# A change to a kernel

A Trainium2 kernel in Tile. Each change is traced through the code before it is run; then its result is given, and at the end why.

## The inputs

From the reference program:

~~~python
D_MODEL = 1024
BATCH = 1
SEQ = 256
DEPTH = 2
N_MIXERS = 2
PLE_DIM = 256
FFN_HIDDEN = ((8 * D_MODEL // 3 + 255) // 256) * 256
DA_HEADS = 8
DA_HEAD_DIM = D_MODEL // (2 * DA_HEADS)
Q_BLOCK = 128
NA_HEADS = 16
NA_HEAD_DIM = D_MODEL // NA_HEADS
GRID_W = 64
NA_KR = 8
NA_KC = 16
NORM_EPS = 1e-6
SUBLN_EPS = 1e-5
DEPTH_2 = 1
N_META = 16
D_MIX = D_MODEL
HEAD_DIM = 64
D_ATTN = D_MIX // 2
N_ATTN_HEADS = D_ATTN // HEAD_DIM
D_CONV = D_MIX - D_ATTN
N_CONV_GROUPS = D_CONV // HEAD_DIM
CONV_WIDTH = 3
D_FF = 4 * D_MODEL
EPS = 1e-5
NEG_INF = -1e30
D_IN_PROJ = 3 * D_ATTN + N_ATTN_HEADS + 3 * D_CONV
_drawn_inputs = setup_inputs
def setup_inputs(seed=0):
    out = dict(first_inputs(seed))
    for name, value in second_inputs(seed + 1).items():
        if name != "x":
            out[name + "_2"] = value
    return out
def setup_inputs(seed=0):
    import zlib
    import numpy as np
    out = dict(_drawn_inputs(seed))
    spreads = {}
    factors = {'norm_ple': 4.416,
     'da_lambda_k1': 8.0,
     'da_lambda_q2': 8.0,
     'out_norm_g_2': 3.834,
     'norm_mlp_g_2': 3.586,
     'final_norm_g_2': 2.697}
    for name, (base, spread) in spreads.items():
        noise = np.random.default_rng([zlib.crc32(name.encode()), seed]).standard_normal(out[name].shape)
        drawn = base * np.exp(spread * noise) if base else spread * noise
        out[name] = __import__('jax').numpy.asarray(drawn.astype(out[name].dtype))
    for name, factor in factors.items():
        out[name] = (out[name] * factor).astype(out[name].dtype)
    return out
~~~

## The kernel

This version passes the check below. Parts that the changes do not touch are left out, as marked.

~~~python
from contextlib import ExitStack
import concourse.bass as bass
import concourse.tile as tile
from concourse import mybir
from concourse._compat import with_exitstack
F32 = mybir.dt.float32
F32R = mybir.dt.float32r
AF = mybir.ActivationFunctionType
ALU = mybir.AluOpType
AX = mybir.AxisListType
PSUM = bass.MemoryType.PSUM
D = 1024
T = 256
NK = 8
FH = 2816
NFB = FH // 128
NMETA = 16
L2 = T + NMETA
NHALF = 313
RAWB = 8
HB = 6
LA = HB - 2
VEC = {}
def _vec_layout():
    o = 0
    for name, n in (
        ("nmix0", 8), ("nmix1", 8), ("nffn0", 8), ("nffn1", 8), ("nple0", 8), ("nple1", 8),
        ("nfin", 8), ("nmix2", 8), ("nmlp2", 8), ("nfin2", 8), ("subln", 1), ("bq", 8), ("bk", 8),
        ("ong", 8), ("cw", 12), ("bf", 1), ("lam", 4),
    ):
        VEC[name] = (o, n)
        o += n
    return o
NVEC = _vec_layout()
C_ID, C_DIST, C_MASK, C_IND, NCST = 0, 128, 640, 1184, 1186
class WeightStream:
    def __init__(self, nc, W, rawp, hp):
        self.nc, self.W, self.rawp, self.hp = nc, W, rawp, hp
        self.plan = []
        self.raw, self.parts = {}, {}
        self.ndma = self.nconv = 0
    def load_to(self, n):
        while self.ndma < min(n, NHALF):
            j = self.ndma
            t = self.rawp.tile([128, 1024], F32, tag="raw", name=f"raw{j}")
            self.nc.sync.dma_start(out=t, in_=self.W[j])
            self.raw[j] = t
            self.ndma += 1
    def conv_to(self, n):
        nc = self.nc
        while self.nconv < min(n, NHALF):
            j = self.nconv
            self.load_to(j + 1)
            raw = self.raw.pop(j)
            hi = self.hp.tile([128, 1024], F32R, tag="whi", name=f"whi{j}")
            lo = self.hp.tile([128, 1024], F32R, tag="wlo", name=f"wlo{j}")
            nc.scalar.copy(out=hi, in_=raw)
            nc.vector.tensor_tensor(out=lo, in0=raw, in1=hi.bitcast(F32), op=ALU.subtract)
            self.parts[j] = (hi, lo)
            self.nconv += 1
            self.load_to(self.nconv + RAWB)
    def take(self, src, n=1):
        i = len(self.plan)
        j, s = divmod(i, 8)
        assert s + n <= 8
        for q in range(n):
            name, layer, r, c = src
            self.plan.append((name, layer, r, c + 128 * q))
        self.conv_to(j + 1 + LA)
        for old in [q for q in self.parts if q < j]:
            del self.parts[old]
        hi, lo = self.parts[j]
        return hi[:, 128 * s:128 * (s + n)], lo[:, 128 * s:128 * (s + n)]
@with_exitstack
def tile_two_block_transformer(
    ctx: ExitStack,
    tc: tile.TileContext,
    W: bass.AP,
# ... lines 79 to 86 left out
):
    nc = tc.nc
    pe, act, dve, pool = nc.tensor, nc.scalar, nc.vector, nc.gpsimd
    rawp = ctx.enter_context(tc.tile_pool(name="rawp", bufs=RAWB))
    hp = ctx.enter_context(tc.tile_pool(name="hp", bufs=HB))
    cp = ctx.enter_context(tc.tile_pool(name="cp", bufs=1))
    xp = ctx.enter_context(tc.tile_pool(name="xp", bufs=2))
    tp = ctx.enter_context(tc.tile_pool(name="tp", bufs=3))
    mmp = ctx.enter_context(tc.tile_pool(name="mmp", bufs=5, space=PSUM))
    axp = ctx.enter_context(tc.tile_pool(name="axp", bufs=3, space=PSUM))
    ws = WeightStream(nc, W, rawp, hp)
    def mm_bank(name="mm"):
        return mmp.tile([128, 512], F32, tag="mm", name=name)
    def aux_bank(name="aux"):
        return axp.tile([128, 512], F32, tag="aux", name=name)
    def tmp(tag, n=T, dt=F32, bufs=None):
        return tp.tile([128, n], dt, tag=tag, name=tag, **({"bufs": bufs} if bufs else {}))
    ctx.enter_context(tc.manual_schedule())
    pin = cp.tile([128, 2, 2, T], F32, name="pin")
    nc.sync.dma_start(out=pin[:, 0], in_=pT[0])
    ws.load_to(2)
    vec = cp.tile([128, NVEC], F32, name="vec")
    nc.sync.dma_start(out=vec, in_=vecs)
    h = [cp.tile([128, T], F32, name=f"h{k}") for k in range(NK)]
    for k in range(NK):
        nc.sync.dma_start(out=h[k], in_=xT[k])
    cs = cp.tile([128, C_DIST], F32, name="cs")
    nc.sync.dma_start(out=cs, in_=cst[:, :C_DIST])
    ws.load_to(5)
    ind = cp.tile([128, 2], F32, name="ind")
    nc.sync.dma_start(out=ind, in_=cst[:, C_IND:C_IND + 2])
    nc.sync.dma_start(out=pin[:, 1], in_=pT[1])
    meta = cp.tile([128, NK, NMETA], F32, name="meta")
    nc.sync.dma_start(out=meta, in_=metaT)
    ws.load_to(RAWB)
    ident = cs[:, C_ID:C_ID + 128]
    ones = cp.tile([128, 128], F32, name="ones")
    dve.memset(ones, 1.0)
    onesn = cp.tile([128, 2], F32, name="onesn")
    dve.memset(onesn, 1.0 / D)
    mhalf = cp.tile([128, 8], F32, name="mhalf")
    pool.memset(mhalf, -0.5)
    def V(name, k=0):
        o, n = VEC[name]
        return vec[:, o + k:o + k + 1]
    def mm3(ps, w, x, start, stop):
        wh, wl = w
        xh, xl = x
        pe.matmul(out=ps, lhsT=wh, rhs=xh, start=start, stop=False)
        pe.matmul(out=ps, lhsT=wl, rhs=xh, start=False, stop=False)
        pe.matmul(out=ps, lhsT=wh, rhs=xl, start=False, stop=stop)
    def gemm_steps(nk, cols, src, rhs, evict, first=4, n=T):
        nm = len(cols)
        groups = [list(range(min(first, nm)))] + [[m] for m in range(first, nm)]
        for g in groups:
            banks = {m: mm_bank(f"mm{m}") for m in g}
            for k in range(nk):
                for m in g:
                    def step(k=k, m=m, banks=banks):
                        name, layer, c = src(cols[m])
                        mm3(banks[m][:, :n], ws.take((name, layer, 128 * k, c)), rhs(k),
                            k == 0, k == nk - 1)
                        if k == nk - 1:
                            evict(m, banks[m])
                    yield step
    def run(steps, hooks=None):
        for i, s in enumerate(steps):
            s()
            if hooks and i in hooks:
                hooks[i]()
    class Norm:
        def __init__(self, g, eps, last=False):
            self.g, self.eps = g, eps
            self.acc = tmp("acc", bufs=2)
            self.x = {}
            self.last = last
        def block(self, k):
            if not self.last:
                self.x[k] = split_scaled(h[k], V(self.g, k), f"x{k}")
            self.sumsq(k)
        def sumsq(self, k):
            if k == 0:
                act.activation(out=self.acc, in_=h[k], func=AF.Square)
            else:
                sq = tmp("sq", bufs=2)
                act.activation(out=sq, in_=h[k], func=AF.Square)
                dve.tensor_tensor(out=self.acc, in0=self.acc, in1=sq, op=ALU.add)
        def col(self):
            self.r = col_rstd(self.acc, self.eps)
            self.dg = diag(self.r)
        def bcast(self):
            ps = bcast_mm(self.dg)
            self.rb = cp.tile([128, T], F32, tag="rb", name="rb", bufs=2)
            act.copy(out=self.rb, in_=ps[:, :T])
            return ps
        def rhs(self, k):
            return self.x[k]
    def split_scaled(src, gcol, tag, n=T):
        xh = xp.tile([128, L2], F32R, tag=f"h{tag}", name=f"h{tag}")
        xl = xp.tile([128, L2], F32R, tag=f"l{tag}", name=f"l{tag}")
        split_into(xh[:, :n], xl[:, :n], src, gcol)
        return xh[:, :n], xl[:, :n]
    def split_into(xh, xl, src, gcol):
        act.activation(out=xh, in_=src, func=AF.Copy, scale=gcol)
        dve.scalar_tensor_tensor(out=xl, in0=src, scalar=gcol, in1=xh.bitcast(F32),
                                 op0=ALU.mult, op1=ALU.subtract)
    def col_ms(acc):
        ps = aux_bank("colps")
        for tb in range(2):
            pe.matmul(out=ps[:, 2 * tb:2 * tb + 2], lhsT=acc[:, 128 * tb:128 * tb + 128],
                      rhs=onesn, start=True, stop=True)
        return ps[:, 0:4:2]
    def rpow(m, n=2, tag="rc"):
        r = cp.tile([128, 8], F32, tag=tag, name=tag, bufs=4)
        pool.tensor_tensor(out=r[:, :n], in0=m[:, :n], in1=mhalf[:, :n], op=ALU.pow)
        return r
    def col_rstd(acc, eps):
        ms = col_ms(acc)
        m = cp.tile([128, 8], F32, tag="mc", name="mc", bufs=4)
        dve.tensor_scalar(out=m[:, :2], in0=ms, scalar1=eps, scalar2=None, op0=ALU.add)
        return rpow(m)
    def diag(r):
        dg = tmp("dg", bufs=2)
        for tb in range(2):
            dve.tensor_scalar(out=dg[:, 128 * tb:128 * tb + 128], in0=ident,
                              scalar1=r[:, tb:tb + 1], scalar2=None, op0=ALU.mult)
        return dg
    def bcast_mm(dg):
        ps = aux_bank("bps")
        for tb in range(2):
            s = slice(128 * tb, 128 * tb + 128)
            pe.matmul(out=ps[:, s], lhsT=ones, rhs=dg[:, s], start=True, stop=True)
        return ps
    def transpose(out, in_):
        k = in_.shape[0]
        pe.transpose(out=out, in_=in_, identity=ident[:k, :k])
    proj = [cp.tile([128, T], F32, name=f"proj{k}") for k in range(NK)]
    def ple_proj(i):
        ph = tp.tile([128, 2, T], F32R, tag="ph", name="ph", bufs=1)
        pl = tp.tile([128, 2, T], F32R, tag="pl", name="pl", bufs=1)
        act.copy(out=ph, in_=pin[:, i])
        dve.tensor_tensor(out=pl, in0=pin[:, i], in1=ph.bitcast(F32), op=ALU.subtract)
        def evict(m, ps):
            act.copy(out=proj[m], in_=ps[:, :T])
        run(gemm_steps(2, range(8), lambda c: ("ple_w_proj", i, 128 * c),
                       lambda k: (ph[:, k], pl[:, k]), evict, first=1))
    def ffn(i, nm, nxt):
        with ExitStack() as es:
            fp = es.enter_context(tc.tile_pool(name=f"ffn{i}", bufs=1))
# ... lines 236 to 238 left out
            def evict(m, ps):
                w, b = order[m]
                if w == "ffn_w_gate":
                    g1 = tmp("t1")
                    dve.tensor_tensor(out=g1, in0=ps[:, :T], in1=nm.rb, op=ALU.mult)
                    s = tmp("t2")
                    act.activation(out=s, in_=g1, func=AF.Silu)
                    st[b] = s
                else:
                    hd = tmp("t3")
                    dve.tensor_tensor(out=hd, in0=ps[:, :T], in1=st.pop(b), op=ALU.mult)
                    hh = fp.tile([128, T], F32R, name=f"hh{b}")
                    hl = fp.tile([128, T], F32R, name=f"hl{b}")
                    act.copy(out=hh, in_=hd)
                    dve.tensor_tensor(out=hl, in0=hd, in1=hh.bitcast(F32), op=ALU.subtract)
                    hid[b] = (hh, hl)
            run(gemm_steps(NK, order, lambda c: (c[0], i, 128 * c[1]), nm.rhs, evict),
                {9: nm.col, 19: nm.bcast})
            def evict2(m, ps):
                t = tmp("t1")
                dve.tensor_tensor(out=t, in0=ps[:, :T], in1=nm.rb, op=ALU.mult)
                dve.tensor_tensor(out=h[m], in0=h[m], in1=t, op=ALU.add)
                nxt.block(m)
            run(gemm_steps(NFB, range(NK), lambda c: ("ffn_w_down", i, 128 * c),
                           lambda k: hid[k], evict2))
    def ple(i, nm, nxt):
        def evict(m, ps):
            g1 = tmp("t1")
            dve.tensor_tensor(out=g1, in0=ps[:, :T], in1=nm.rb, op=ALU.mult)
            s = tmp("t2")
            act.activation(out=s, in_=g1, func=AF.Sigmoid)
            t = tmp("t3")
            dve.tensor_tensor(out=t, in0=s, in1=proj[m], op=ALU.mult)
            dve.tensor_tensor(out=h[m], in0=h[m], in1=t, op=ALU.add)
            nxt.block(m)
        run(gemm_steps(NK, range(NK), lambda c: ("ple_w_gate", i, 128 * c), nm.rhs, evict),
            {9: nm.col, 19: nm.bcast})
    def out_proj(name, layer, parts, nxt):
        def evict(m, ps):
            dve.tensor_tensor(out=h[m], in0=ps[:, :T], in1=h[m], op=ALU.add)
            nxt.block(m)
        return gemm_steps(NK, range(NK), lambda c: (name, layer, 128 * c),
                          lambda k: parts[k], evict)
    def take_n(it, n):
        for _ in range(n):
            s = next(it, None)
            if s is None:
                return
            s()
    def v_natural(name, nm, evict):
        banks = [[mm_bank(f"v{tb}{n}") for n in range(2)] for tb in range(2)]
        for k in range(NK):
            xh, xl = nm.rhs(k)
            for n in range(2):
                wh, wl = ws.take((name, 0, 128 * k, 2 * D + 512 * n), 4)
                for tb in range(2):
                    s = slice(128 * tb, 128 * tb + 128)
                    ps = banks[tb][n]
                    pe.matmul(out=ps, lhsT=xh[:, s], rhs=wh, start=(k == 0), stop=False)
                    pe.matmul(out=ps, lhsT=xh[:, s], rhs=wl, start=False, stop=False)
                    pe.matmul(out=ps, lhsT=xl[:, s], rhs=wh, start=False, stop=(k == NK - 1))
            if k == 2:
                nm.col()
# ... lines 302 to 306 left out
    def diff_attention(nm, nxt):
        with ExitStack() as es:
            ap = es.enter_context(tc.tile_pool(name="da", bufs=3))
            dist = ap.tile([128, 2, T], F32, name="dist", bufs=1)
# ... lines 311 to 313 left out
            lp = ap.tile([128, 2], F32, name="lp", bufs=1)
            dve.tensor_tensor(out=lp, in0=vec[:, o0:o0 + 2], in1=vec[:, o0 + 2:o0 + 4], op=ALU.mult)
            lps = aux_bank("lps")
            pe.matmul(out=lps[:, :2], lhsT=ones, rhs=lp, start=True, stop=True)
            le = ap.tile([128, 2], F32, name="le", bufs=1)
            act.activation(out=le, in_=lps[:, :2], func=AF.Exp)
            lam = ap.tile([128, 1], F32, name="lam", bufs=1)
            lam_init = 0.8 - 0.6 * 1.0
            dve.tensor_scalar(out=lam, in0=le[:, 0:1], scalar1=le[:, 1:2], scalar2=lam_init,
                              op0=ALU.subtract, op1=ALU.add)
            sub8 = ap.tile([128, 1], F32, name="sub8", bufs=1)
            dve.tensor_scalar(out=sub8, in0=V("subln"), scalar1=1.0 - lam_init, scalar2=None,
                              op0=ALU.mult)
            vt = [ap.tile([128, D], F32, name=f"v{tb}", bufs=1) for tb in range(2)]
            def evict_v(tb, n, ps):
                act.activation(out=vt[tb][:, 512 * n:512 * n + 512], in_=ps, func=AF.Copy,
                               scale=nm.r[:, tb:tb + 1])
            v_natural("da_w_qkv", nm, evict_v)
            rb8 = ap.tile([128, T], F32, name="rb8", bufs=1)
            act.mul(out=rb8, in_=nm.rb, mul=-0.125)
            S = {}
            def project(i):
                qt = ap.tile([128, T], F32, tag="q", name="q")
                kt = ap.tile([128, T], F32, tag="k", name="k")
                def evict(m, ps):
                    dve.tensor_tensor(out=(qt, kt)[m], in0=ps[:, :T], in1=(rb8, nm.rb)[m],
                                      op=ALU.mult)
                run(gemm_steps(NK, range(2), lambda c: ("da_w_qkv", 0, D * c + 128 * i), nm.rhs,
                               evict, first=1))
                S[i] = dict(q=qt, k=kt)
            def scores(i):
                s = S[i]
                bt = ap.tile([128, 2, T], F32, tag="bt", name="bt", bufs=2)
                act.mul(out=bt, in_=dist, mul=2.0 ** -(i + 1))
                mn = ap.tile([128, 4], F32, tag="mn", name="mn")
                sm = ap.tile([128, 4], F32, tag="sm", name="sm")
# ... lines 350 to 356 left out
                for qb in range(2):
                    e = ap.tile([128, 2, T], F32, tag="e", name="e", bufs=4)
# ... lines 359 to 368 left out
            def combine(i):
                s = S[i]
                rc = ap.tile([128, 4], F32, tag="rcp", name="rcp")
                dve.reciprocal(out=rc, in_=s["sm"])
                c1 = ap.tile([128, 2], F32, tag="c1", name="c1")
                dve.tensor_scalar(out=c1, in0=rc[:, 1:4:2], scalar1=lam, scalar2=None, op0=ALU.mult)
                s["a"] = []
                for qb in range(2):
                    e = s["e"][qb]
                    act.activation(out=e[:, 1], in_=e[:, 1], func=AF.Copy, scale=c1[:, qb:qb + 1])
                    a = ap.tile([128, T], F32, tag="a", name="a", bufs=4)
# ... lines 380 to 382 left out
            def trans(i):
                s = S[i]
                ps = aux_bank("T")
                for qb in range(2):
                    for kb in range(2):
                        transpose(ps[:, kb * T + 128 * qb:kb * T + 128 * qb + 128],
                                  s["a"][qb][:, 128 * kb:128 * kb + 128])
                aT = ap.tile([128, 2, T], F32, tag="aT", name="aT", bufs=2)
                act.copy(out=aT, in_=ps.rearrange("p (a b) -> p a b", a=2))
                s["aT"] = aT
            def av(i):
# ... lines 394 to 401 left out
                ss = ap.tile([128, 2], F32, tag="ss", name="ss")
# ... lines 403 to 407 left out
                m = ap.tile([128, 2], F32, tag="ms", name="ms")
# ... lines 409 to 411 left out
                on = ap.tile([128, T], F32, tag="on", name="on", bufs=2)
# ... lines 413 to 418 left out
            def outT_(i):
                s = S.pop(i)
                ps = aux_bank("oT")
                for qb in range(2):
                    sl = slice(128 * qb, 128 * qb + 128)
                    transpose(ps[:, sl], s["on"][:, sl])
                o[i] = split_scaled(ps[:, :T], sub8, f"x{i}")
            wo = out_proj("da_w_o", 0, o, nxt)
            H = 8
# ... lines 428 to 443 left out
    def nbr_attention(nm, nxt):
        with ExitStack() as es:
            ap = es.enter_context(tc.tile_pool(name="na", bufs=3))
            vt = [ap.tile([128, D], F32, name=f"v{tb}", bufs=1) for tb in range(2)]
            bv = ap.tile([128, D], F32, name="bv", bufs=1)
            nc.sync.dma_start(out=bv, in_=bvb)
            bias = {}
            def load_bias(hd):
                b = ap.tile([128, 2, T], F32, tag="nb", name="nb", bufs=4)
                nc.sync.dma_start(out=b, in_=nab[hd])
                bias[hd] = b
            for hd in range(2):
                load_bias(hd)
            bq8 = ap.tile([128, NK], F32, name="bq8", bufs=1)
# ... lines 458 to 460 left out
            def evict_v(tb, n, ps):
                sl = slice(512 * n, 512 * n + 512)
                dve.scalar_tensor_tensor(out=vt[tb][:, sl], in0=ps, scalar=nm.r[:, tb:tb + 1],
                                         in1=bv[:, sl], op0=ALU.mult, op1=ALU.add)
            v_natural("na_w_qkv", nm, evict_v)
            S = {}
            def project(j):
                qt = ap.tile([128, T], F32, tag="q", name="q")
                kt = ap.tile([128, T], F32, tag="k", name="k")
                def evict(m, ps):
                    t = tmp("t1")
                    dve.tensor_tensor(out=t, in0=ps[:, :T], in1=nm.rb, op=ALU.mult)
                    if m == 0:
                        act.activation(out=qt, in_=t, func=AF.Identity, scale=0.125,
                                       bias=bq8[:, j:j + 1])
                    else:
                        act.activation(out=kt, in_=t, func=AF.Identity, bias=V("bk", j))
# ... lines 478 to 483 left out
            def scores(j):
                s = S[j]
                mx = ap.tile([128, 4], F32, tag="mn", name="mx")
                nx = ap.tile([128, 4], F32, tag="nx", name="nx")
                sm = ap.tile([128, 4], F32, tag="sm", name="sm")
                rc = ap.tile([128, 4], F32, tag="rcp", name="rcp")
                for hh in range(2):
                    b = bias.pop(2 * j + hh)
                    ps = aux_bank("sc")
                    e = ap.tile([128, 2, T], F32, tag="e", name="e", bufs=4)
# ... lines 494 to 512 left out
            def combine(j):
                s = S[j]
                dve.reciprocal(out=s["rc"], in_=s["sm"])
                for hh in range(2):
                    e = s["e"][hh]
                    for qb in range(2):
                        c = 2 * hh + qb
                        dve.tensor_scalar(out=e[:, qb], in0=e[:, qb], scalar1=s["rc"][:, c:c + 1],
                                          scalar2=None, op0=ALU.mult)
            def trans(j):
                s = S[j]
                s["aT"] = {}
                for hh in range(2):
                    ps = aux_bank("T")
                    for qb in range(2):
                        for kb in range(2):
                            transpose(ps[:, kb * T + 128 * qb:kb * T + 128 * qb + 128],
                                      s["e"][hh][:, qb, 128 * kb:128 * kb + 128])
                    aT = ap.tile([128, 2, T], F32, tag="aT", name="aT", bufs=4)
                    act.copy(out=aT, in_=ps.rearrange("p (a b) -> p a b", a=2))
                    s["aT"][hh] = aT
            o = {}
            def av(j):
                s = S.pop(j)
                ps = aux_bank("av")
                for hh in range(2):
# ... lines 539 to 542 left out
                xh = xp.tile([128, L2], F32R, tag=f"hx{j}", name=f"hx{j}")
                xl = xp.tile([128, L2], F32R, tag=f"lx{j}", name=f"lx{j}")
                act.copy(out=xh[:, :T], in_=ps[:, :T])
                dve.tensor_tensor(out=xl[:, :T], in0=ps[:, :T], in1=xh[:, :T].bitcast(F32),
                                  op=ALU.subtract)
                o[j] = (xh[:, :T], xl[:, :T])
            wo = out_proj("na_w_o", 0, o, nxt)
            H = 8
            for i in range(H + 2):
                if i < H:
                    project(i)
                else:
                    take_n(wo, (12, 12)[i - H])
                if 0 <= i - 2 < H:
# ... lines 557 to 564 left out
    class Norm2(Norm):
        def __init__(self):
            super().__init__("nfin", 1e-6)
            self.acc2 = tmp("acc2", bufs=1)
            self.gg = cp.tile([128, NK], F32, name="gg")
            o1, o2 = VEC["nfin"][0], VEC["nmix2"][0]
            dve.tensor_tensor(out=self.gg, in0=vec[:, o1:o1 + NK], in1=vec[:, o2:o2 + NK],
                              op=ALU.mult)
            for k in range(NK):
                xh = xp.tile([128, L2], F32R, tag=f"hx{k}", name=f"hx{k}")
                xl = xp.tile([128, L2], F32R, tag=f"lx{k}", name=f"lx{k}")
                split_into(xh[:, :NMETA], xl[:, :NMETA], meta[:, k], V("nmix2", k))
                self.x[k] = (xh, xl)
            accm = tmp("accm", 128, bufs=1)
            dve.memset(accm, 0.0)
            mq = tmp("mq", 128, bufs=1)
            act.activation(out=mq, in_=meta.rearrange("p k t -> p (k t)"), func=AF.Square)
            dve.tensor_reduce(out=accm[:, :NMETA], in_=mq.rearrange("p (k t) -> p t k", k=NK),
                              axis=AX.X, op=ALU.add)
            ps = aux_bank("colm")
            pe.matmul(out=ps[:, :2], lhsT=accm, rhs=onesn, start=True, stop=True)
            m = cp.tile([128, 8], F32, tag="mc", name="mcm", bufs=4)
            dve.tensor_scalar(out=m[:, :1], in0=ps[:, 0:1], scalar1=1e-5, scalar2=None, op0=ALU.add)
            r = rpow(m, 1)
            dg = tmp("dg", bufs=2)
            dve.tensor_scalar(out=dg[:, :128], in0=ident, scalar1=r[:, 0:1], scalar2=None,
                              op0=ALU.mult)
            ps = aux_bank("bm")
            pe.matmul(out=ps[:, :128], lhsT=ones, rhs=dg[:, :128], start=True, stop=True)
            self.R = cp.tile([128, L2], F32, name="R")
            act.copy(out=self.R[:, :NMETA], in_=ps[:, :NMETA])
        def block(self, k):
            xh, xl = self.x[k]
            split_into(xh[:, NMETA:], xl[:, NMETA:], h[k], self.gg[:, k:k + 1])
            self.sumsq(k)
            sq = self.acc2 if k == 0 else tmp("sq", bufs=2)
            act.activation(out=sq, in_=h[k], func=AF.Square, scale=V("nfin", k))
            if k:
                dve.tensor_tensor(out=self.acc2, in0=self.acc2, in1=sq, op=ALU.add)
        def col(self):
            self.r = col_rstd(self.acc, self.eps)
            ms2 = col_ms(self.acc2)
            m = cp.tile([128, 8], F32, tag="mc", name="mc2", bufs=4)
            dve.tensor_tensor(out=m[:, :2], in0=ms2, in1=self.r[:, :2], op=ALU.mult)
            dve.tensor_tensor(out=m[:, :2], in0=m[:, :2], in1=self.r[:, :2], op=ALU.mult)
            dve.tensor_scalar(out=m[:, :2], in0=m[:, :2], scalar1=1e-5, scalar2=None, op0=ALU.add)
            r2 = rpow(m)
            dve.tensor_tensor(out=r2[:, :2], in0=r2[:, :2], in1=self.r[:, :2], op=ALU.mult)
            self.dg = diag(r2)
            self.dg1 = diag(self.r)
        def bcast(self):
            ps = bcast_mm(self.dg)
            act.copy(out=self.R[:, NMETA:], in_=ps[:, :T])
            ps = bcast_mm(self.dg1)
            self.rb = cp.tile([128, T], F32, tag="rb", name="rb1", bufs=2)
            act.copy(out=self.rb, in_=ps[:, :T])
    def mixer2(nm, nxt):
        with ExitStack() as es:
            ap = es.enter_context(tc.tile_pool(name="fa", bufs=2))
            mask = ap.tile([128, 2, L2], F32, name="mask", bufs=1)
            nc.sync.dma_start(out=mask, in_=cst[:, C_MASK:C_MASK + 2 * L2].rearrange(
                "p (a b) -> p a b", a=2))
            R8 = ap.tile([128, T], F32, name="R8", bufs=1)
            R2 = ap.tile([128, L2], F32, name="R2", bufs=1)
            cum = ap.tile([32, L2], F32, name="cum", bufs=1)
            cumq = ap.tile([128, 2, 8], F32, name="cumq", bufs=1)
            S = {j: {} for j in range(4)}
            o = {}
            QK = {"k": 512, "q": 0, "v": 1024, "f": 1536, "b": 1544, "c": 2056, "u": 2568}
            def after_bcast():
                nm.bcast()
                act.mul(out=R8, in_=nm.R[:, NMETA:], mul=-0.125)
                act.activation(out=R2, in_=nm.R, func=AF.Square)
            def gate(ps):
                def t(nm_):
                    return ap.tile([32, L2], F32, tag=nm_, name=nm_, bufs=1)
                z, e, w, w2, acc = t("fz"), t("fe"), t("fw"), t("fw2"), t("facc")
                dve.tensor_tensor(out=z, in0=ps[:32, :L2], in1=nm.R[:32], op=ALU.mult)
                dve.tensor_scalar(out=z, in0=z, scalar1=V("bf")[:32], scalar2=None, op0=ALU.add)
                dve.tensor_scalar(out=e, in0=z, scalar1=-1.0, scalar2=None, op0=ALU.mult)
                dve.tensor_tensor(out=e, in0=e, in1=z, op=ALU.min)
                act.activation(out=e, in_=e, func=AF.Exp)
                dve.tensor_scalar(out=w, in0=e, scalar1=2.0, scalar2=None, op0=ALU.add)
                dve.reciprocal(out=w, in_=w)
                dve.tensor_tensor(out=w, in0=w, in1=e, op=ALU.mult)
                dve.tensor_tensor(out=w2, in0=w, in1=w, op=ALU.mult)
                dve.tensor_scalar(out=acc, in0=w2, scalar1=1.0 / 15, scalar2=1.0 / 13,
                                  op0=ALU.mult, op1=ALU.add)
                for c in (11, 9, 7, 5, 3, 1):
                    dve.tensor_tensor(out=acc, in0=acc, in1=w2, op=ALU.mult)
                    dve.tensor_scalar(out=acc, in0=acc, scalar1=1.0 / c, scalar2=None, op0=ALU.add)
                dve.scalar_tensor_tensor(out=acc, in0=acc, scalar=2.0, in1=w, op0=ALU.mult,
                                         op1=ALU.mult)
                dve.scalar_tensor_tensor(out=acc, in0=z, scalar=0.0, in1=acc, op0=ALU.min,
                                         op1=ALU.subtract)
                dve.memset(w, 1.0)
                dve.tensor_tensor_scan(out=cum, data0=w, data1=acc, initial=0.0, op0=ALU.mult,
                                       op1=ALU.add)
            def cum_cols():
                ps = aux_bank("cq")
                for qb in range(2):
                    c0 = NMETA + 128 * qb
                    pe.transpose(out=ps[:, 32 * qb:32 * qb + 32], in_=cum[:, c0:c0 + 128],
                                 identity=ident[:32, :32])
                dve.tensor_copy(out=cumq, in_=ps[:, :64].rearrange("p (a b) -> p a b", a=2)[:, :, :8])
            def evict_qkv(what, j, ps):
# ... lines 671 to 673 left out
                elif what == "k":
                    s["k"] = ap.tile([128, L2], F32, tag="k", name="k")
                    dve.tensor_tensor(out=s["k"], in0=ps[:, :L2], in1=nm.R, op=ALU.mult)
                elif what == "q":
                    s["q"] = ap.tile([128, T], F32, tag="q", name="q")
                    dve.tensor_tensor(out=s["q"], in0=ps[:, NMETA:L2], in1=R8, op=ALU.mult)
                else:
                    s["vT"] = ap.tile([128, L2], F32, tag="vT", name="vT")
                    dve.tensor_tensor(out=s["vT"], in0=ps[:, :L2], in1=nm.R, op=ALU.mult)
            def rhs_all(k):
                xh, xl = nm.x[k]
                return xh, xl
            def src(c):
                what, j = c
                return ("w_in_2", 0, (QK[what] + 128 * j) if what != "f" else -1)
            def project(items, first, hooks=None):
                run(gemm_steps(NK, items, src, rhs_all,
                               lambda m, ps: evict_qkv(items[m][0], items[m][1], ps),
                               first=first, n=L2), hooks)
            def v_trans(j):
                s = S[j]
                ps = aux_bank("vt")
                for i, (a, b) in enumerate(((16, 144), (144, 272), (0, 16))):
                    pe.transpose(out=ps[:b - a, 128 * i:128 * i + 128], in_=s["vT"][:, a:b],
                                 identity=ident)
                v = ap.tile([128, 3, 128], F32, tag="v", name="v")
                act.copy(out=v[:, :2], in_=ps[:, :256].rearrange("p (a b) -> p a b", a=2))
                act.copy(out=v[:16, 2], in_=ps[:16, 256:384])
                s["v"] = v
            def scores(j):
                s = S[j]
                mn = ap.tile([128, 4], F32, tag="mn", name="mn")
                s["sm"] = ap.tile([128, 4], F32, tag="sm", name="sm")
                s["e"] = {}
                for hh in range(2):
# ... lines 709 to 720 left out
                    for qb in range(2):
# ... lines 722 to 724 left out
                        dk = ap.tile([128, L2], F32, tag="dk", name="dk", bufs=3)
# ... lines 726 to 728 left out
                        e = ap.tile([128, L2], F32, tag="e", name="e", bufs=6)
# ... lines 730 to 735 left out
            def trans(j):
# ... lines 737 to 739 left out
                for hh in range(2):
# ... lines 741 to 747 left out
                    aT = ap.tile([128, 384], F32, tag="aT", name="aT", bufs=3)
                    act.copy(out=aT, in_=ps[:, :384])
                    s["aT"][hh] = aT
                am = ap.tile([16, 512], F32, tag="am", name="am", bufs=1)
                act.copy(out=am, in_=pm[:16])
                s["am"] = am
            def av(j):
# ... lines 755 to 770 left out
                rs = ap.tile([128, 4, 1], F32, tag="rs", name="rs")
                dve.reciprocal(out=rs[:, :, 0], in_=s["sm"])
                on = ap.tile([128, 4, 64], F32, tag="on", name="on")
# ... lines 774 to 777 left out
                ss = ap.tile([128, 4], F32, tag="ss", name="ss")
# ... lines 779 to 782 left out
                r = ap.tile([128, 4, 1], F32, tag="rr", name="rr")
# ... lines 784 to 786 left out
            def out_trans(j):
                on = S[j]["on"].rearrange("p a b -> p (a b)")
                ps = aux_bank("oT")
                for qb in range(2):
                    sl = slice(128 * qb, 128 * qb + 128)
                    transpose(ps[:, sl], on[:, sl])
                o[j] = split_scaled(ps[:, :T], V("ong", j), f"x{j}")
            C = {}
            def evict_conv(what, j, ps):
                if what == "c":
                    C["cu"] = ap.tile([128, L2], F32, tag="cu", name="cu")
                    dve.tensor_tensor(out=C["cu"], in0=ps[:, :L2], in1=R2, op=ALU.mult)
                elif what == "u":
                    cu = C["cu"]
                    dve.tensor_tensor(out=cu, in0=ps[:, :L2], in1=cu, op=ALU.mult)
                    y = ap.tile([128, T], F32, tag="y", name="y")
                    act.activation(out=y, in_=cu[:, 14:14 + T], func=AF.Copy, scale=V("cw", j))
                    for kk in (1, 2):
                        dve.scalar_tensor_tensor(out=y, in0=cu[:, 14 + kk:14 + kk + T],
                                                 scalar=V("cw", 4 * kk + j), in1=y, op0=ALU.mult,
                                                 op1=ALU.add)
                    C["y"] = y
                else:
                    y = C["y"]
                    bR = tmp("t1")
                    dve.tensor_tensor(out=bR, in0=ps[:, NMETA:L2], in1=nm.R[:, NMETA:], op=ALU.mult)
                    dve.tensor_tensor(out=y, in0=y, in1=bR, op=ALU.mult)
                    sq = tmp("sq", bufs=2)
                    act.activation(out=sq, in_=y, func=AF.Square)
                    C[j] = (y, sq)
            def conv(j, mid=None):
                items = [("c", j), ("u", j), ("b", j)]
                run(gemm_steps(NK, items, src, rhs_all,
                               lambda m, ps: evict_conv(items[m][0], j, ps), first=1, n=L2), mid)
            def conv_norm(j):
                y, sq = C[j]
                ps = aux_bank("cg")
                for tb in range(2):
                    pe.matmul(out=ps[:, 2 * tb:2 * tb + 2], lhsT=sq[:, 128 * tb:128 * tb + 128],
                              rhs=ind, start=True, stop=True)
                m = ap.tile([128, 4], F32, tag="cm", name="cm")
                dve.tensor_scalar(out=m, in0=ps[:, :4], scalar1=1e-5, scalar2=None, op0=ALU.add)
                r = ap.tile([128, 4, 1], F32, tag="cr", name="cr")
                pool.tensor_tensor(out=r[:, :, 0], in0=m, in1=mhalf[:, :4], op=ALU.pow)
                re = ap.tile([128, 4, 64], F32, tag="cre", name="cre")
                dve.tensor_copy(out=re, in_=r.to_broadcast([128, 4, 64]))
                C["re", j] = re
            def conv_out(j):
                y, _ = C.pop(j)
                re = C.pop(("re", j)).rearrange("p a b -> p (a b)")
                ps = aux_bank("cT")
                for tb in range(2):
                    sl = slice(128 * tb, 128 * tb + 128)
                    transpose(ps[:, sl], re[:, sl])
                dve.tensor_tensor(out=y, in0=y, in1=ps[:, :T], op=ALU.mult)
                o[4 + j] = split_scaled(y, V("ong", 4 + j), f"x{4 + j}")
            project([("f", 0), ("k", 0), ("q", 0), ("v", 0)], 4, {9: nm.col, 21: after_bcast})
            for k in range(NK):
                dve.scalar_tensor_tensor(out=h[k], in0=h[k], scalar=V("nfin", k), in1=nm.rb,
                                         op0=ALU.mult, op1=ALU.mult)
            project([("k", 1), ("q", 1), ("v", 1)], 1, {7: lambda: v_trans(0)})
            cum_cols()
            scores(0)
            project([("k", 2), ("q", 2), ("v", 2)], 1, {7: lambda: v_trans(1)})
            trans(0)
            scores(1)
            av(0)
            project([("k", 3), ("q", 3), ("v", 3)], 1, {7: lambda: v_trans(2)})
            out_trans(0)
            trans(1)
            scores(2)
            av(1)
            conv(0, {7: lambda: v_trans(3)})
            out_trans(1)
            trans(2)
            scores(3)
            av(2)
            conv(1, {7: lambda: conv_norm(0), 15: lambda: conv_out(0)})
            out_trans(2)
            trans(3)
            conv(2, {1: lambda: av(3), 7: lambda: conv_norm(1), 11: lambda: out_trans(3),
                     15: lambda: conv_out(1)})
            conv(3, {7: lambda: conv_norm(2), 15: lambda: conv_out(2)})
            wo = out_proj("w_out_2", 0, o, nxt)
            take_n(wo, 6)
# ... lines 872 to 875 left out
    def ff2(nm, nxt):
        with ExitStack() as es:
            fp = es.enter_context(tc.tile_pool(name="ff", bufs=1))
            r2b = fp.tile([128, T], F32, name="r2b")
            hid = {}
            def bc():
                ps = nm.bcast()
                act.activation(out=r2b, in_=ps[:, :T], func=AF.Square)
            for half in range(2):
                def evict(m, ps):
                    rl = tmp("t2")
                    act.activation(out=rl, in_=ps[:, :T], func=AF.Relu)
                    sq = tmp("t1")
                    dve.tensor_tensor(out=sq, in0=rl, in1=rl, op=ALU.mult)
                    hh = fp.tile([128, T], F32R, tag=f"hh{m}", name=f"hh{m}")
                    hl = fp.tile([128, T], F32R, tag=f"hl{m}", name=f"hl{m}")
                    act.copy(out=hh, in_=sq)
                    dve.tensor_tensor(out=hl, in0=sq, in1=hh.bitcast(F32), op=ALU.subtract)
                    hid[m] = (hh, hl)
                run(gemm_steps(NK, range(16), lambda c: ("w_ff1_2", 0, 2048 * half + 128 * c),
                               nm.rhs, evict), None if half else {9: nm.col, 19: bc})
                def evict2(m, ps):
                    t = tmp("t1")
                    dve.tensor_tensor(out=t, in0=ps[:, :T], in1=r2b, op=ALU.mult)
                    dve.tensor_tensor(out=h[m], in0=h[m], in1=t, op=ALU.add)
                    if half:
                        nxt.block(m)
                run(gemm_steps2(16, half, hid, evict2))
    def gemm_steps2(nk, half, hid, evict):
        groups = [list(range(4))] + [[m] for m in range(4, NK)]
        for g in groups:
            banks = {m: mm_bank(f"mm{m}") for m in g}
            for k in range(nk):
                for m in g:
                    def step(k=k, m=m, banks=banks):
                        mm3(banks[m][:, :T], ws.take(("w_ff2_2", 0, 2048 * half + 128 * k, 128 * m)),
                            hid[k], k == 0, k == nk - 1)
                        if k == nk - 1:
                            evict(m, banks[m])
                    yield step
    ple_proj(0)
    n = Norm("nmix0", 1e-6)
    for k in range(NK):
        n.block(k)
    nf = Norm("nffn0", 1e-6)
    diff_attention(n, nf)
    npl = Norm("nple0", 1e-6)
    ffn(0, nf, npl)
    n = Norm("nmix1", 1e-6)
    ple(0, npl, n)
    nf = Norm("nffn1", 1e-6)
    nbr_attention(n, nf)
    npl = Norm("nple1", 1e-6)
    ffn(1, nf, npl)
    ple_proj(1)
    n2 = Norm2()
    ple(1, npl, n2)
    nm = Norm("nmlp2", 1e-5)
    mixer2(n2, nm)
    fin = Norm("nfin2", 1e-5, last=True)
    ff2(nm, fin)
    fin.col()
    fin.bcast()
    for k in range(NK):
        y = tmp("t1")
        dve.scalar_tensor_tensor(out=y, in0=h[k], scalar=V("nfin2", k), in1=fin.rb, op0=ALU.mult,
                                 op1=ALU.mult)
        nc.sync.dma_start(out=outT[k], in_=y)
    assert len(ws.plan) == 8 * NHALF, len(ws.plan)
    return ws.plan
def _consts(np):
    c = np.zeros((128, NCST), np.float32)
# ... lines 948 to 950 left out
    for qb in range(2):
        c[:, C_DIST + T * qb:C_DIST + T * qb + T] = np.abs(128 * qb + p - kk)
        key = np.arange(L2)[None, :]
        c[:, C_MASK + L2 * qb:C_MASK + L2 * qb + L2] = np.where(
            key <= NMETA + 128 * qb + p, 0.0, 1e30)
    c[:64, C_IND] = 1.0 / 64
    c[64:, C_IND + 1] = 1.0 / 64
    return c
def _layout(inp, np):
    f = {k: np.asarray(v) for k, v in inp.items()}
    def cols(a):
        return a.reshape(-1, 128).T
    vec = np.zeros((128, NVEC), np.float32)
    def put(name, a):
        o, n = VEC[name]
        vec[:a.shape[0], o:o + n] = a
# ... lines 967 to 993 left out
    p = f["p"][:, 0].transpose(0, 2, 1).reshape(2, 2, 128, T).transpose(0, 2, 1, 3)
    meta = f["meta_tokens_2"].T.reshape(NK, 128, NMETA).transpose(1, 0, 2)
    bvb = np.broadcast_to(f["na_b_qkv"][0, 2 * D:][None], (128, D))
    return dict(xT=x, pT=p, metaT=meta, vecs=vec, bvb=bvb, nab=nab, cst=_consts(np))
def _weights(inp, plan, np):
    f = {}
    out = np.zeros((NHALF, 128, 1024), np.float32)
    for i, (name, layer, r, c) in enumerate(plan):
        if name not in f:
# ... lines 1003 to 1005 left out
        if c < 0:
            out[j, :, 128 * s:128 * s + 8] = w[r:r + 128, 1536:1544]
        else:
            out[j, :, 128 * s:128 * s + 128] = w[r:r + 128, c:c + 128]
    return out
def kernel(**inputs):
# ... lines 1012 to 1014 left out
    lay = {k: np.ascontiguousarray(v) for k, v in _layout(inputs, np).items()}
    nc = bacc.Bacc("TRN2", target_bir_lowering=False, num_devices=1)
    shapes = [("W", (NHALF, 128, 1024))] + [(k, v.shape) for k, v in lay.items()]
    args = [nc.dram_tensor(f"in_{k}", s, F32, kind="ExternalInput").ap() for k, s in shapes]
    args.append(nc.dram_tensor("out_0", (NK, 128, T), F32, kind="ExternalOutput").ap())
# ... lines 1020 to 1027 left out
~~~

## The check

Each version is built for the chip and then run in the instruction-level simulator with its race detector on. The run must end, and the outputs must be finite and agree with the reference within bounds. A version can fail by a data race, a semaphore race, a deadlock, NaN or inf, wrong values, a read of memory that it has not written, or a refusal by the build. The simulator fills memory that was never written with NaN and refuses most reads of bytes that still belong to an earlier tile. Tile gives a tile its slot at its first write; tiles of one tag take their slots in the order in which the code first writes them, while other ready work may be reordered; a deadlock over slots is found when the kernel is built.

## Change 1, to the kernel above

~~~diff
--- before.py
+++ after.py
@@ -18,7 +18,7 @@
 L2 = T + NMETA
 NHALF = 313
 RAWB = 8
-HB = 6
+HB = 5
 LA = HB - 2
 VEC = {}
 def _vec_layout():
@@ -38,7 +38,8 @@
         self.nc, self.W, self.rawp, self.hp = nc, W, rawp, hp
         self.plan = []
         self.raw, self.parts = {}, {}
-        self.ndma = self.nconv = 0
+        self.ndma = self.nconv = self.nhi = 0
+        self.later = []
     def load_to(self, n):
         while self.ndma < min(n, NHALF):
             j = self.ndma
@@ -48,17 +49,29 @@
             self.ndma += 1
     def conv_to(self, n):
         nc = self.nc
-        while self.nconv < min(n, NHALF):
-            j = self.nconv
-            self.load_to(j + 1)
+        for j in range(self.nconv, min(n, NHALF)):
+            self.hi_to(j + 2)
             raw = self.raw.pop(j)
-            hi = self.hp.tile([128, 1024], F32R, tag="whi", name=f"whi{j}")
+            hi = self.parts[j]
             lo = self.hp.tile([128, 1024], F32R, tag="wlo", name=f"wlo{j}")
-            nc.scalar.copy(out=hi, in_=raw)
             nc.vector.tensor_tensor(out=lo, in0=raw, in1=hi.bitcast(F32), op=ALU.subtract)
             self.parts[j] = (hi, lo)
             self.nconv += 1
             self.load_to(self.nconv + RAWB)
+    def hi_to(self, n):
+        for j in range(self.nhi, min(n, NHALF)):
+            self.load_to(j + 1)
+            hi = self.hp.tile([128, 1024], F32R, tag="whi", name=f"whi{j}", bufs=HB + 1)
+            self.nc.scalar.copy(out=hi, in_=self.raw[j])
+            self.parts[j] = hi
+            self.nhi += 1
+    def defer(self, fn):
+        while len(self.later) > 3:
+            self.later.pop(0)()
+        self.later.append(fn)
+    def flush(self):
+        while self.later:
+            self.later.pop(0)()
     def take(self, src, n=1):
         i = len(self.plan)
         j, s = divmod(i, 8)
@@ -66,7 +79,9 @@
         for q in range(n):
             name, layer, r, c = src
             self.plan.append((name, layer, r, c + 128 * q))
-        self.conv_to(j + 1 + LA)
+        if s == 0:
+            self.conv_to(j + 1 + LA)
+            self.flush()
         for old in [q for q in self.parts if q < j]:
             del self.parts[old]
         hi, lo = self.parts[j]
@@ -162,7 +177,7 @@
             self.last = last
         def block(self, k):
             if not self.last:
-                self.x[k] = split_scaled(h[k], V(self.g, k), f"x{k}")
+                self.x[k] = split_scaled(h[k], V(self.g, k), f"x{k}", later=True)
             self.sumsq(k)
         def sumsq(self, k):
             if k == 0:
@@ -170,8 +185,10 @@
             else:
                 sq = tmp("sq", bufs=2)
                 act.activation(out=sq, in_=h[k], func=AF.Square)
-                dve.tensor_tensor(out=self.acc, in0=self.acc, in1=sq, op=ALU.add)
+                ws.defer(lambda: dve.tensor_tensor(
+                    out=self.acc, in0=self.acc, in1=sq, op=ALU.add))
         def col(self):
+            ws.flush()
             self.r = col_rstd(self.acc, self.eps)
             self.dg = diag(self.r)
         def bcast(self):
@@ -181,15 +198,20 @@
             return ps
         def rhs(self, k):
             return self.x[k]
-    def split_scaled(src, gcol, tag, n=T):
+    def split_scaled(src, gcol, tag, n=T, later=False):
         xh = xp.tile([128, L2], F32R, tag=f"h{tag}", name=f"h{tag}")
         xl = xp.tile([128, L2], F32R, tag=f"l{tag}", name=f"l{tag}")
-        split_into(xh[:, :n], xl[:, :n], src, gcol)
+        split_into(xh[:, :n], xl[:, :n], src, gcol, later)
         return xh[:, :n], xl[:, :n]
-    def split_into(xh, xl, src, gcol):
+    def split_into(xh, xl, src, gcol, later=False):
         act.activation(out=xh, in_=src, func=AF.Copy, scale=gcol)
-        dve.scalar_tensor_tensor(out=xl, in0=src, scalar=gcol, in1=xh.bitcast(F32),
-                                 op0=ALU.mult, op1=ALU.subtract)
+        def lo():
+            dve.scalar_tensor_tensor(out=xl, in0=src, scalar=gcol, in1=xh.bitcast(F32),
+                                     op0=ALU.mult, op1=ALU.subtract)
+        if later:
+            ws.defer(lo)
+        else:
+            lo()
     def col_ms(acc):
         ps = aux_bank("colps")
         for tb in range(2):
@@ -250,7 +272,8 @@
                     hh = fp.tile([128, T], F32R, name=f"hh{b}")
                     hl = fp.tile([128, T], F32R, name=f"hl{b}")
                     act.copy(out=hh, in_=hd)
-                    dve.tensor_tensor(out=hl, in0=hd, in1=hh.bitcast(F32), op=ALU.subtract)
+                    ws.defer(lambda: dve.tensor_tensor(
+                        out=hl, in0=hd, in1=hh.bitcast(F32), op=ALU.subtract))
                     hid[b] = (hh, hl)
             run(gemm_steps(NK, order, lambda c: (c[0], i, 128 * c[1]), nm.rhs, evict),
                 {9: nm.col, 19: nm.bcast})
@@ -595,13 +618,15 @@
             act.copy(out=self.R[:, :NMETA], in_=ps[:, :NMETA])
         def block(self, k):
             xh, xl = self.x[k]
-            split_into(xh[:, NMETA:], xl[:, NMETA:], h[k], self.gg[:, k:k + 1])
+            split_into(xh[:, NMETA:], xl[:, NMETA:], h[k], self.gg[:, k:k + 1], later=True)
             self.sumsq(k)
-            sq = self.acc2 if k == 0 else tmp("sq", bufs=2)
+            sq = self.acc2 if k == 0 else tmp("sq2", bufs=2)
             act.activation(out=sq, in_=h[k], func=AF.Square, scale=V("nfin", k))
             if k:
-                dve.tensor_tensor(out=self.acc2, in0=self.acc2, in1=sq, op=ALU.add)
+                ws.defer(lambda: dve.tensor_tensor(
+                    out=self.acc2, in0=self.acc2, in1=sq, op=ALU.add))
         def col(self):
+            ws.flush()
             self.r = col_rstd(self.acc, self.eps)
             ms2 = col_ms(self.acc2)
             m = cp.tile([128, 8], F32, tag="mc", name="mc2", bufs=4)
@@ -890,7 +915,8 @@
                     hh = fp.tile([128, T], F32R, tag=f"hh{m}", name=f"hh{m}")
                     hl = fp.tile([128, T], F32R, tag=f"hl{m}", name=f"hl{m}")
                     act.copy(out=hh, in_=sq)
-                    dve.tensor_tensor(out=hl, in0=sq, in1=hh.bitcast(F32), op=ALU.subtract)
+                    ws.defer(lambda: dve.tensor_tensor(
+                        out=hl, in0=sq, in1=hh.bitcast(F32), op=ALU.subtract))
                     hid[m] = (hh, hl)
                 run(gemm_steps(NK, range(16), lambda c: ("w_ff1_2", 0, 2048 * half + 128 * c),
                                nm.rhs, evict), None if half else {9: nm.col, 19: bc})
@@ -917,6 +943,7 @@
     n = Norm("nmix0", 1e-6)
     for k in range(NK):
         n.block(k)
+        ws.flush()
     nf = Norm("nffn0", 1e-6)
     diff_attention(n, nf)
     npl = Norm("nple0", 1e-6)
@@ -934,6 +961,7 @@
     mixer2(n2, nm)
     fin = Norm("nfin2", 1e-5, last=True)
     ff2(nm, fin)
+    ws.flush()
     fin.col()
     fin.bcast()
     for k in range(NK):
~~~

### Trace

1. The diff, hunk by hunk.
 - `HB = 5`, so `LA` is 3. `wlo` has 5 slots and `whi` gets `bufs=HB + 1`, which is 6.
 - `WeightStream` gains `nhi` and the list `later`.
 - `conv_to` is split. `hi_to` writes `whi` on ScalarE one chunk ahead, and `conv_to` writes `wlo` on VectorE.
 - `defer` and `flush` hold VectorE closures in a list.
 - `take` converts and flushes only at `s == 0`.
 - `Norm.block`, `sumsq` and `split_into` defer the `xl` write and the `acc` add (tags `lx*`, `sq`, `acc`). `col` flushes.
 - The `hl` write in `ffn` is deferred; it reads `hd`, tag `t3`.
 - `Norm2.block` defers its low part and both adds, with a new tag `sq2` of 2 slots.
 - The `hl` write in `ff2` is deferred; it reads `sq`, tag `t1`.
 - The main body flushes after each first `n.block(k)` and before `fin.col()`.

2. Weight stream, first trips. At `take` 0, `conv_to(4)` runs j=0..3. For j=0, `hi_to(2)` writes whi0 and whi1, then wlo0 is written. At j=3, `hi_to(5)` writes whi4. Live are whi0..4 (5 of 6) and wlo0..3 (4 of 5). At chunk 1, j=4: whi5 takes the sixth slot and wlo4 the fifth. At chunk 2, whi6 and wlo5 reuse the slots of chunk 0, whose matmuls were all traced before. At the end `min(n, NHALF)` stops both loops at 313. The slots close in program order.

3. Raw tiles. `self.load_to(self.nconv + RAWB)` follows the `wlo` write of j, so raw(j+8) reuses raw(j) after both its readers, the copy in `hi_to` and the subtract, have been traced. `self.parts[j] = hi` is replaced by the pair before `take` unpacks it, because `conv_to(j+4)` has covered j. The deletion loop only drops keys below j. This closes.

4. Space. `wlo` loses one 4096-byte slot, `whi` stays at 6, and `sq2` adds two of 1024 bytes. The net is smaller, so no sum is needed.

5. Do the deferred closures bind the wrong variables? `sq`, `hl`, `sq` with `hh`, `xl`, `src` and `gcol` are locals of one call of `evict`, `sumsq`, `block` or `split_into`, so each closure keeps its own. `self.acc` belongs to one Norm. Binding is sound. The operands are the same VectorE ones as before.

6. Is a deferred output read before its write is traced? Every gemm starts at a multiple of 8 takes: 16 in `ple_proj`, 64 in `v_natural`, 16 per `project`, 8 per column at NK=8, 22·8 in the down projection, 16·8 in `gemm_steps2`. The first `take` of the next gemm therefore has s=0 and flushes before its matmuls. In `mm3(..., ws.take(...), rhs(k), ...)` the take is evaluated before any matmul. `col` flushes before `acc` is read, and `ws.flush()` precedes `fin.col()`. The rewrite of `h[k]` in `mixer2` follows a project and so a flush. This closes.

7. Do the slots survive deferral? A reader kept in `later` is traced after later writers. `defer` pops while the length exceeds 3, then appends, so up to 4 readers stay pending. Flushes come only at s=0. In a group of four columns the evictions occur at the last k: takes 28..31 for NK=8, which are s=4,5,6,7. No flush falls between evictions 0..3.

8. `Norm.block` in such a group. Block 0 leaves [lo0]. Block 1 gives [lo0, lo1, add1]. Block 2 gives [lo1, add1, lo2, add2]. Block 3 pops lo1 and leaves [add1, lo2, add2, lo3], then ScalarE writes sq3 into the 2-slot tag `sq`. Its slot is that of sq1, whose reader add1 is traced just afterwards, when `defer(add3)` pops it. The writer is on ScalarE and the reader on VectorE, and nothing on VectorE ahead of add1 needs sq3. Taken per engine, this is a late release without a cycle.

9. `Norm2.block` defers three items per block. In block 2, `defer(add2)` pops lo1 and the last defer pops add1. In block 3 the low-part defer pops the `acc2` add of block 1. Both tags have their slot before the next write. This closes.

10. `fin` has `last=True` and defers only adds. At block 3 the list is [add1, add2], sq3 is written by ScalarE, and add1 is traced at the next take's flush. The VectorE `wlo` write ahead of it reads a `whi` copied one chunk earlier, before sq3. Again there is no cycle per engine.

11. `ffn`: a group of four holds gate and up columns (`order` is left out). Each up column defers one `hl`. If the group has two of each, at most 2 of 3 `t3` slots wait at a flush. The unseen line is not relied on.

12. `ff2.evict`: `sq = tmp("t1")` has 3 slots, from `tp` with `bufs=3`. The first group is m=0..3, evicted at takes 28..31 with no flush.
 - m=0: VectorE writes t1#0; hl0 is deferred. List [hl0].
 - m=1: t1#1. List [hl0, hl1].
 - m=2: t1#2. List [hl0, hl1, hl2]. Length 3 never triggers a pop.
 - m=3: `dve.tensor_tensor(out=sq, in0=rl, in1=rl, op=ALU.mult)` needs a fourth `t1` slot. t1#0 is still to be read by hl0, which has not been traced.
 The writer of t1#3 and the reader hl0 are both on VectorE. `defer(hl3)` comes after the write and pops nothing, since the list is only 3 long; hl0 is traced at take 32's flush, also behind a `wlo` write.

13. Can something else free the slot? The only flushes are take s=0, `col`, and the main body. The hooks `{9: nm.col, 19: bc}` run at steps 9 and 19, before take 28. Earlier `t1` tiles have all their readers traced and do not add a slot. The old code traced `hl` before the next `sq`, so the release came first.

14. Could the order be turned round? The kernel enters `tc.manual_schedule()`, which points to the traced order being kept on an engine. The Trainium skill's PSUM page says VectorE's queue is strict FIFO, so the chip does not let hl0 pass the write. VectorE then stands at the write of t1#3, waiting for the release by hl0 behind it. Only a builder that moves ready hl0 ahead would escape.

15. Weighing. Weight slots, closures, first reads and space hold. The `sq` overruns in steps 8 and 10 cross engines and may resolve. The `t1` overrun in `ff2` has waiter and releaser on one in-order engine, on every run of the first group. The forecast is a slot deadlock, found when the kernel is built. What remains open is whether the builder reorders ready VectorE work under this schedule mode.

Verdict before the run: it deadlocks (chance of passing: 10 in 100).

### Result

The version deadlocked.

~~~text
DeadlockException: Deadlock detected!
Tile raw264_10705 (needed by I-10706, InstDMACopy from kernel.py::47) is waiting for a slot of tag 'raw' of pool 'rawp' (bufs=8); all of that tag's slots are held by raw256_10371, raw257_10412, raw258_10451, raw259_10490, raw260_10538, raw261_10570, raw262_10610, raw263_10646.
Tile t1_10695 (needed by I-10696, InstTensorTensor from kernel.py::914) is waiting for a slot of tag 't1' (without tag= or offset=, a tile's tag is its name) of pool 'tp' (bufs=3); all of that tag's slots are held by t1_10665, t1_10675, t1_10685.
If the tiles on a line above must be live at the same time, raise bufs= for their tag or give some of them another tag.
  line 1048, in kernel: with tile.TileContext(nc) as tc:
~~~

## Trying a fix

Step 12 found it: t1_10695 waits at line 914 behind t1_10665, t1_10675 and t1_10685; raw264 merely queues behind. A repair must trace hl0 before the fourth `sq` write. Lowering `defer`'s threshold does so without extra space, and covers `t3` too.

~~~diff
--- before.py
+++ after.py
@@ -67,5 +67,5 @@
             self.nhi += 1
     def defer(self, fn):
-        while len(self.later) > 3:
+        while len(self.later) > 1:
             self.later.pop(0)()
         self.later.append(fn)
~~~

At m=2 `defer` now pops hl0 and leaves [hl1, hl2], so t1#3 finds its release traced earlier on VectorE; at most three `t1` tiles overlap. Space is unchanged. In `fin`, sq3 still precedes add1 in the trace, but ScalarE waits there and VectorE reaches add1 without it. Step 8's similar overrun did not stop the build before `ff2`. The remaining risk is a fault later than chunk 264, which the failed build may have hidden. Chance of passing: 90 in 100.

The patched version passed the check.

The run confirms a cure, though not on a chip. The try's "must trace hl0 before" is too strong: a fourth `t1` slot would also do. The forecast's "later than chunk 264" is off: the blocked write falls in chunk 252, and raw264 is a load ahead. The threshold serves all `defer` calls, so it adds order where only `ff2` needed it, and gives up part of the deferral depth in `Norm` and `Norm2`.

## Why change 1 failed

The rule comes from the message and the stated slot rule: a rotating slot frees only after its tile's readers, and, where an engine keeps the traced order as it did here, a reader traced behind the waiting write on the same engine cannot release it. Before the change, `evict` traced each `hl` subtract before the next `sq` write, so the release always came first.

On a chip. The build stops while the instructions are being ordered, so no program exists and nothing reaches a chip.

The trace in hindsight. The forecast was right. Steps 12 and 13 decided it. Step 6, "16 per `project`", is false for `mixer2`, whose calls take 32 or 24; both are multiples of 8, so its conclusion stands. Step 7, "Flushes come only at s=0", is false: both `col` methods and the main body flush too, as step 13 lists. Step 9, "three items per block", is false for block 0, which defers one. The result settles step 14's doubt: the build did not move hl0 ahead of the waiting write. In the patched version step 8's `sq` overrun is gone, since block 2 now pops add1 before sq3 is written. Step 10's remains in the trace, with add1 popped just after sq3, and did not stop the build. Step 11 rested partly on the left-out `order`.

To carry over. When the last reader of a rotating tile is put in a deferred list, compare the readers that can be pending at the next write of that tag with its slot count, between real flush points. Check whether the waiting write and the deferred reader share an engine, or whether work ahead of the reader on its own engine waits, directly or through other engines, for that write.
